# Ordering of the first token tile's final-norm tail inside the hand-synchronised block, with the matching scheduler-managed tail of the second tile

A Trainium2 kernel in Tile, reviewed for correctness before it was run.

## The reference

~~~python
import jax, jax.numpy as jnp
from jax import lax
import numpy as np
D_MODEL = 2048
BATCH = 1
SEQ = 256
DEPTH = 1
D_MIX = D_MODEL
D_GMLP = D_MIX // 2
GMLP_GROUPS = 8
GMLP_GROUP_DIM = D_GMLP // GMLP_GROUPS
GMLP_CHUNK = 128
D_MLSTM = D_MIX - D_GMLP
MLSTM_HEADS = 4
MLSTM_HEAD_DIM = D_MLSTM // MLSTM_HEADS
MLSTM_CHUNK = 128
CONV_WIDTH = 4
PEER_HEADS = 8
PEER_N_KEYS = 128
PEER_N_EXPERTS = PEER_N_KEYS * PEER_N_KEYS
PEER_QUERY_DIM = 256
PEER_HALF_DIM = PEER_QUERY_DIM // 2
PEER_TOPK = 16
PEER_TOKEN_BLOCK = 128
N_MOD = 6
EPS = 1e-6
IN_COLS = 2 * D_GMLP + 4 * D_MLSTM + 2 * MLSTM_HEADS
IN_SPLITS = (D_GMLP, 2 * D_GMLP, 2 * D_GMLP + 2 * D_MLSTM,
             2 * D_GMLP + 3 * D_MLSTM, 2 * D_GMLP + 4 * D_MLSTM)
kernel_name = "hybrid_gmlp_mlstm_peer_block"
def rms_norm(x, gain):
    xf = x.astype(jnp.float32)
    y = xf * lax.rsqrt(jnp.mean(xf * xf, axis=-1, keepdims=True) + EPS)
    return (y * gain.astype(jnp.float32)).astype(x.dtype)
def causal_depthwise_conv(x, w, b):
    y = lax.conv_general_dilated(
        x, w[:, None, :].astype(x.dtype), window_strides=(1,),
        padding=[(CONV_WIDTH - 1, 0)], dimension_numbers=("NWC", "WIO", "NWC"),
        feature_group_count=x.shape[-1])
    return y + b
def gmlp_spatial_gating(u, v, norm_g, w_spatial, b_spatial):
    B, S, _ = u.shape
    nc = S // GMLP_CHUNK
    u = u.reshape(B, nc, GMLP_CHUNK, GMLP_GROUPS, GMLP_GROUP_DIM)
    v = rms_norm(v.reshape(B, nc, GMLP_CHUNK, GMLP_GROUPS, GMLP_GROUP_DIM), norm_g)
    pos = jnp.arange(GMLP_CHUNK)
    causal = pos[:, None] >= pos[None, :]
    w = jnp.where(causal, w_spatial, 0)
    mixed = jnp.einsum("gts,bnsgc->bntgc", w, v) + b_spatial.T[None, None, :, :, None]
    return (u * mixed).reshape(B, S, D_GMLP)
def mlstm_chunkwise(q, k, v, i_pre, log_f):
    out_dtype = v.dtype
    q, k, v = (t.astype(jnp.float32) for t in (q, k, v))
    i_pre, log_f = i_pre.astype(jnp.float32), log_f.astype(jnp.float32)
    B, H, S, d = q.shape
    L = MLSTM_CHUNK
    nc = S // L
    q = q * (d ** -0.5)
    def to_chunks(t):
        return jnp.moveaxis(t.reshape(B, H, nc, L, *t.shape[3:]), 2, 0)
    xs = tuple(to_chunks(t) for t in (q, k, v, i_pre, log_f))
    pos = jnp.arange(L)
    causal = pos[:, None] >= pos[None, :]
    def step(carry, inp):
        C, n, m = carry
        qb, kb, vb, ib, fb = inp
        b = jnp.cumsum(fb, axis=-1)
        log_d = jnp.where(causal, b[..., :, None] - b[..., None, :] + ib[..., None, :], -jnp.inf)
        a = b + m[..., None]
        m_comb = jnp.maximum(a, jnp.max(log_d, axis=-1))
        w_intra = jnp.exp(log_d - m_comb[..., None])
        w_inter = jnp.exp(a - m_comb)
        s = jnp.einsum("bhtd,bhsd->bhts", qb, kb) * w_intra
        num = (jnp.einsum("bhts,bhsd->bhtd", s, vb)
               + w_inter[..., None] * jnp.einsum("bhtd,bhde->bhte", qb, C))
        den = jnp.sum(s, axis=-1) + w_inter * jnp.einsum("bhtd,bhd->bht", qb, n)
        h = num / jnp.maximum(jnp.abs(den), jnp.exp(-m_comb))[..., None]
        b_last = b[..., -1]
        log_w = b_last[..., None] - b + ib
        m_new = jnp.maximum(b_last + m, jnp.max(log_w, axis=-1))
        w_state = jnp.exp(log_w - m_new[..., None])
        decay = jnp.exp(b_last + m - m_new)
        C_new = decay[..., None, None] * C + jnp.einsum("bhs,bhsd,bhse->bhde", w_state, kb, vb)
        n_new = decay[..., None] * n + jnp.einsum("bhs,bhsd->bhd", w_state, kb)
        return (C_new, n_new, m_new), h
    init = (jnp.zeros((B, H, d, d), jnp.float32), jnp.zeros((B, H, d), jnp.float32),
            jnp.zeros((B, H), jnp.float32))
    _, h = lax.scan(step, init, xs)
    return jnp.moveaxis(h, 0, 2).reshape(B, H, S, d).astype(out_dtype)
def peer_ffn(h, w_query, sub_keys_1, sub_keys_2, expert_down, expert_up):
    B, S, D = h.shape
    T = B * S
    x = h.reshape(T, D)
    q = (x @ w_query).reshape(T, PEER_HEADS, 2, PEER_HALF_DIM)
    s1 = jnp.einsum("thc,kc->thk", q[:, :, 0], sub_keys_1)
    s2 = jnp.einsum("thc,kc->thk", q[:, :, 1], sub_keys_2)
    v1, i1 = lax.top_k(s1, PEER_TOPK)
    v2, i2 = lax.top_k(s2, PEER_TOPK)
    cand_s = (v1[..., :, None] + v2[..., None, :]).reshape(T, PEER_HEADS, PEER_TOPK * PEER_TOPK)
    cand_i = (i1[..., :, None] * PEER_N_KEYS + i2[..., None, :]).reshape(T, PEER_HEADS, PEER_TOPK * PEER_TOPK)
    top_s, top_pos = lax.top_k(cand_s, PEER_TOPK)
    idx = jnp.take_along_axis(cand_i, top_pos, axis=-1)
    gates = jax.nn.softmax(top_s.astype(jnp.float32), axis=-1).astype(x.dtype)
    nb = T // PEER_TOKEN_BLOCK
    def expert_block(args):
        xb, ib, gb = args
        u = expert_down[ib]
        act = jax.nn.gelu(jnp.einsum("td,thkd->thk", xb, u), approximate=False)
        return jnp.einsum("thk,thkd->td", gb * act, expert_up[ib])
    y = lax.map(expert_block, (x.reshape(nb, PEER_TOKEN_BLOCK, D),
                               idx.reshape(nb, PEER_TOKEN_BLOCK, PEER_HEADS, PEER_TOPK),
                               gates.reshape(nb, PEER_TOKEN_BLOCK, PEER_HEADS, PEER_TOPK)))
    return y.reshape(B, S, D)
def setup_inputs(seed: int = 0) -> dict:
    key = jax.random.key(seed)
    ks = jax.random.split(key, 24)
    nrm = jax.random.normal
    D, H, dh = D_MODEL, MLSTM_HEADS, MLSTM_HEAD_DIM
    b_gates = jnp.concatenate(
        [0.1 * nrm(ks[6], (DEPTH, H)),
         jnp.linspace(3.0, 6.0, H)[None, :] + 0.1 * nrm(ks[7], (DEPTH, H))], axis=-1)
    return {
        "x": nrm(ks[0], (BATCH, SEQ, D)),
        "c": nrm(ks[1], (BATCH, D)),
        "ada_w": nrm(ks[2], (DEPTH, D, N_MOD * D)) * (0.5 * D ** -0.5),
        "ada_b": 0.02 * nrm(ks[3], (DEPTH, N_MOD * D)),
        "norm_mix_g": 1.0 + 0.02 * nrm(ks[4], (DEPTH, D)),
        "w_in": nrm(ks[5], (DEPTH, D, IN_COLS)) * D ** -0.5,
        "b_gates": b_gates,
        "conv_w": nrm(ks[8], (DEPTH, CONV_WIDTH, 2 * D_MLSTM)) * CONV_WIDTH ** -0.5,
        "conv_b": 0.02 * nrm(ks[9], (DEPTH, 2 * D_MLSTM)),
        "gmlp_norm_g": 1.0 + 0.02 * nrm(ks[10], (DEPTH, GMLP_GROUPS, GMLP_GROUP_DIM)),
        "gmlp_w_spatial": nrm(ks[11], (DEPTH, GMLP_GROUPS, GMLP_CHUNK, GMLP_CHUNK)) * (0.5 * GMLP_CHUNK ** -0.5),
        "gmlp_b_spatial": 1.0 + 0.02 * nrm(ks[12], (DEPTH, GMLP_GROUPS, GMLP_CHUNK)),
        "mlstm_norm_g": 1.0 + 0.02 * nrm(ks[13], (DEPTH, H, dh)),
        "w_out": nrm(ks[14], (DEPTH, D_MIX, D)) * D_MIX ** -0.5,
        "norm_ffn_g": 1.0 + 0.02 * nrm(ks[15], (DEPTH, D)),
        "peer_w_query": nrm(ks[16], (DEPTH, D, PEER_HEADS * PEER_QUERY_DIM)) * D ** -0.5,
        "peer_sub_keys_1": nrm(ks[17], (DEPTH, PEER_N_KEYS, PEER_HALF_DIM)) * PEER_HALF_DIM ** -0.5,
        "peer_sub_keys_2": nrm(ks[18], (DEPTH, PEER_N_KEYS, PEER_HALF_DIM)) * PEER_HALF_DIM ** -0.5,
        "peer_expert_down": nrm(ks[19], (DEPTH, PEER_N_EXPERTS, D)) * D ** -0.5,
        "peer_expert_up": nrm(ks[20], (DEPTH, PEER_N_EXPERTS, D)) * PEER_HEADS ** -0.5,
        "final_norm_g": 1.0 + 0.02 * nrm(ks[21], (D,)),
    }
def reference(x, c, ada_w, ada_b, norm_mix_g, w_in, b_gates, conv_w, conv_b, gmlp_norm_g,
              gmlp_w_spatial, gmlp_b_spatial, mlstm_norm_g, w_out, norm_ffn_g, peer_w_query,
              peer_sub_keys_1, peer_sub_keys_2, peer_expert_down, peer_expert_up, final_norm_g):
    B, S, _ = x.shape
    H, dh = MLSTM_HEADS, MLSTM_HEAD_DIM
    def heads(t):
        return t.reshape(B, S, H, dh).transpose(0, 2, 1, 3)
    for l in range(DEPTH):
        mod = jax.nn.silu(c) @ ada_w[l] + ada_b[l]
        shift_m, scale_m, gate_m, shift_f, scale_f, gate_f = jnp.split(mod[:, None, :], N_MOD, axis=-1)
        h = rms_norm(x, norm_mix_g[l]) * (1 + scale_m) + shift_m
        proj = h @ w_in[l]
        u_g, v_g, qk_m, v_m, o_m, if_m = jnp.split(proj, IN_SPLITS, axis=-1)
        y_g = gmlp_spatial_gating(jax.nn.gelu(u_g, approximate=False),
                                  jax.nn.gelu(v_g, approximate=False),
                                  gmlp_norm_g[l], gmlp_w_spatial[l], gmlp_b_spatial[l])
        qk = jax.nn.silu(causal_depthwise_conv(qk_m, conv_w[l], conv_b[l]))
        q_m, k_m = jnp.split(qk, 2, axis=-1)
        i_pre, f_pre = jnp.split(if_m + b_gates[l], 2, axis=-1)
        log_f = jax.nn.log_sigmoid(f_pre.astype(jnp.float32))
        h_m = mlstm_chunkwise(heads(q_m), heads(k_m), heads(v_m),
                              i_pre.transpose(0, 2, 1), log_f.transpose(0, 2, 1))
        h_m = rms_norm(h_m.transpose(0, 2, 1, 3), mlstm_norm_g[l]) * jax.nn.sigmoid(o_m).reshape(B, S, H, dh)
        y_m = h_m.reshape(B, S, D_MLSTM)
        mix = jnp.concatenate([y_g, y_m], axis=-1) @ w_out[l]
        x = x + gate_m * mix
        h = rms_norm(x, norm_ffn_g[l]) * (1 + scale_f) + shift_f
        x = x + gate_f * peer_ffn(h, peer_w_query[l], peer_sub_keys_1[l], peer_sub_keys_2[l],
                                  peer_expert_down[l], peer_expert_up[l])
    return rms_norm(x, final_norm_g)
_drawn_inputs = setup_inputs
def setup_inputs(seed=0):
    import zlib
    import numpy as np
    out = dict(_drawn_inputs(seed))
    spreads = {}
    factors = {'ada_b': 2.924,
     'norm_mix_g': 8.0,
     'conv_b': 200.0,
     'gmlp_norm_g': 64.0,
     'gmlp_b_spatial': 24.904,
     'mlstm_norm_g': 200.0,
     'norm_ffn_g': 50.392,
     'final_norm_g': 7.368,
     'conv_w': 8.0}
    for name, (base, spread) in spreads.items():
        noise = np.random.default_rng([zlib.crc32(name.encode()), seed]).standard_normal(out[name].shape)
        drawn = base * np.exp(spread * noise) if base else spread * noise
        out[name] = __import__('jax').numpy.asarray(drawn.astype(out[name].dtype))
    for name, factor in factors.items():
        out[name] = (out[name] * factor).astype(out[name].dtype)
    return out
~~~

## The kernel before

This version failed with a data race:

~~~text
RaceCondition: Single-core race (core 0)
READ(yt_13890) without proper synchronization with prior op WRITE(yt_13890) which is DVE instruction #2209, but this READ is only synchronized with DVE instructions through #2205.
Prior Instruction I-18839 : DVE TensorTensor wait:S[s_tl]>=48 out=[dt.float32@yt_13890_set:[[512, 128], [1, 512]]] in=[dt.float32@ps_y00_13829_set:[[512, 128], [1, 512]], dt.float32@tailbuf_13888_set+4096:[[8192, 128], [1, 512]]] op=AluOpType.mult 
Current Instruction I-18840 : DVE TensorTensor out=[dt.float32@tailbuf_13888_set:[[8192, 128], [1, 512]]] in=[dt.float32@tailbuf_13888_set:[[8192, 128], [1, 512]], dt.float32@yt_13890_set:[[512, 128], [1, 512]]] op=AluOpType.add  update:S[s_x]++1
~~~

Parts that the change does not touch are left out, as marked.

~~~python
from contextlib import ExitStack
import concourse.bass as bass
import concourse.tile as tile
from concourse import mybir
from concourse.masks import make_identity
from concourse._compat import with_exitstack
F32 = mybir.dt.float32
F32R = mybir.dt.float32r
BF16 = mybir.dt.bfloat16
U32 = mybir.dt.uint32
I32 = mybir.dt.int32
AF = mybir.ActivationFunctionType
ALU = mybir.AluOpType
AX = mybir.AxisListType
PSUM = bass.MemoryType.PSUM
DRAM = bass.MemoryType.DRAM
P = 128
D = 2048
KT = D // P
T = 256
EPS = 1e-6
NE = 128
NS_E = NE - 1
TOPK = 16
NEG = -3.0e38
BIG = 3.0e4
N_NATIVE_O = 0
BG_RATE = 2.48
TCH = 64
GP = 8
NR, NA, NS, NW = 5, 4, 3, 3
PRE, PRR = 3, 5
AB = 4
TL = 12
ZL = 3
HP = 100
HSPLIT = {2: 0, 4: 1, 6: 0, 8: 1, 12: 0}
R_V, R_O, R_Q, R_U, R_W = 1.0, 1.0, 1.0, 0.5, 1.0
HP2 = 200
@with_exitstack
def block_kernel(ctx: ExitStack, tc: tile.TileContext, I: dict, out: bass.AP):
    nc = tc.nc
    cst = ctx.enter_context(tc.tile_pool(name="cst", bufs=1))
    dr = ctx.enter_context(tc.tile_pool(name="dr", bufs=1, space=DRAM))
    wp = ctx.enter_context(tc.tile_pool(name="wp", bufs=2))
    psp = ctx.enter_context(tc.tile_pool(name="psp", bufs=8, space=PSUM))
    agD = dr.tile([NS_E * P + 1, 2 * T], F32, name="agD")
    agV = agD[0 : NS_E * P, :].rearrange("(i p) c -> p i c", p=P)
    x1D = dr.tile([2, P, D], F32, name="x1D")
    gfD = dr.tile([1, D], F32, name="gfD")
    def bank(name):
        return psp.tile([P, 512], F32, tag="bank", name=name)
    mm = nc.tensor.matmul
    cT = cst.tile([P, KT], F32, name="cT")
    nc.sync.dma_start(cT, I["cT"])
    xp_cm = tc.tile_pool(name="xp", bufs=1, side="right")
    xp = xp_cm.__enter__()
    xT = xp.tile([P, KT, T], F32, name="xT")
    nc.scalar.dma_start(xT, I["xT"])
    adaB = cst.tile([P, 96], F32, name="adaB")
    nc.scalar.dma_start(adaB, I["adaB"])
    gmixT = cst.tile([P, KT], F32, name="gmixT")
    nc.scalar.dma_start(gmixT, I["gmixT"])
    gffnT = cst.tile([P, KT], F32, name="gffnT")
    nc.scalar.dma_start(gffnT, I["gffnT"])
    ident = cst.tile([P, P], F32, name="ident")
    make_identity(nc, ident)
    ones = cst.tile([P, P], F32, name="ones")
    nc.gpsimd.memset(ones, 1.0)
    junk = cst.tile([P, 1], F32, name="junk")
    epst = cst.tile([P, 1], F32, name="epst")
    nc.gpsimd.memset(epst, EPS)
    sT = cst.tile([P, KT], F32, name="sT")
    nc.scalar.activation(sT, cT, AF.Silu)
    shiftM = cst.tile([P, KT], F32, name="shiftM")
    gsM = cst.tile([P, KT], F32, name="gsM")
    gateM = cst.tile([P, KT], F32, name="gateM")
    shiftF = cst.tile([P, KT], F32, name="shiftF")
    gsF = cst.tile([P, KT], F32, name="gsF")
    class Ada:
# ... lines 81 to 83 left out
        def piece(self):
            ncol = self.ncol
            if self.acc is None:
                self.acc = wp.tile([P, 1024], F32, tag="acc", name="acc")
            rp = KT // self.n
            both = self.ncol == 512 and self.i % 2 == 0
            raw = wp.tile([P, 2048], F32, tag="raw" if both else "araw", bufs=3 if both else 2, name="araw")
# ... lines 91 to 108 left out
    def ada_cols(acc, ncol, bcol):
# ... lines 110 to 113 left out
        mod = wp.tile([P, 8], F32, tag="mod", name="mod")
        nc.vector.tensor_tensor(mod[:, :n], ps[:, :n], adaB[:, bcol : bcol + n], op=ALU.add)
        return mod
    def load_raw(src):
        raw = wp.tile([P, 2048], F32, tag="raw", bufs=3, name="raw")
# ... lines 119 to 121 left out
    def load_split(src, slots=None):
        raw = load_raw(src)
        Hs, Ls = [], []
        for q in range(2):
            if slots is None or slots[q] is None:
                H = wp.tile([P, 1024], F32R, tag="H", bufs=3, name="H")
                L = wp.tile([P, 1024], F32R, tag="L", bufs=3, name="L")
            else:
                H, L = slots[q]()
# ... lines 131 to 137 left out
    def gemm_t(src, hT, name, order=tuple(range(KT))):
        H, L = load_split(src)
# ... lines 140 to 162 left out
    def gemm_2(src, hT, name):
        H, L = load_split(src)
# ... lines 165 to 171 left out
    def rstd_bcast(ps, tmp_pool, name):
        sd = tmp_pool.tile([P, T], F32, tag="rstd", name=name + "_sd")
        nc.scalar.activation(sd, ps[:, :T], AF.Sqrt, bias=epst, scale=1.0 / D)
        r = tmp_pool.tile([P, T], F32, tag="rstd", name=name)
# ... lines 176 to 181 left out
    hp = ctx.enter_context(tc.tile_pool(name="hp", bufs=1))
    mx_cm = tc.tile_pool(name="mx", bufs=1)
    mx = mx_cm.__enter__()
    pa_cm = tc.tile_pool(name="pa", bufs=4, reuse_waits="tile")
    pa = pa_cm.__enter__()
    ps_n = bank("ps_n")
    for q in range(4):
        sq = pa.tile([P, 1536], F32, tag="w3", name="sq")[:, :1024].rearrange("p (a b) -> p a b", a=4)
        nc.scalar.activation(sq, xT[:, 4 * q : 4 * q + 4, :], AF.Square)
        for j in range(4):
            mm(ps_n[:, :T], ones, sq[:, j, :], start=(q == 0 and j == 0), stop=(q == 3 and j == 3))
    rstd = rstd_bcast(ps_n, wp, "rstd_m")
    xhat = mx.tile([P, KT, T], F32, tag="b16", name="xhat")
    hT = hp.tile([P, KT, 2, T], F32R, tag="hT", name="hT_m")
# ... lines 196 to 208 left out
    wg = pa.tile([P, KT * 36], F32, tag="wg", bufs=1, name="wg")
    ps_g = bank("ps_gate")
    for kb in range(8):
# ... lines 212 to 217 left out
        for k in (k0, k0 + 1):
            emit_h(hT, k, xhat[:, k, :], xhat[:, k, :], gsM, shiftM)
            w3 = pa.tile([P, 1536], F32, tag="w3", name="w3")
# ... lines 221 to 224 left out
    my_cm = tc.tile_pool(name="my", bufs=1, reuse_waits="tile")
    my = my_cm.__enter__()
    with tc.issue_after(last_dma):
        bgt = mx.tile([36, 1], F32, name="bgt")
        nc.sync.dma_start(bgt, I["bg"])
        convw = mx.tile([P, KT, 4], F32, name="convw")
        nc.sync.dma_start(convw, I["convw"])
        convb = mx.tile([P, KT], F32, name="convb")
        nc.sync.dma_start(convb, I["convb"])
        wsp = mx.tile([P, 8, P], F32, name="wsp")
        nc.sync.dma_start(wsp, I["wspT"])
        bsp = mx.tile([P, 8, P], F32, name="bsp")
        nc.sync.dma_start(bsp, I["bsp"].to_broadcast([P, 8 * P]).rearrange("p (g t) -> p g t", g=8))
        gng = mx.tile([P, 8], F32, name="gng")
        nc.sync.dma_start(gng, I["gng"])
        mng = mx.tile([P, 8], F32, name="mng")
        nc.sync.dma_start(mng, I["mng"])
        sel = mx.tile([4, 4 * P], F32, name="sel")
        nc.sync.dma_start(sel, I["sel"])
        selc = mx.tile([P, 4, 4], F32, name="selc")
# ... lines 245 to 248 left out
    bigm = mx.tile([P, T], F32, name="bigm")
# ... lines 250 to 253 left out
    zer = mx.tile([4, T], F32, name="zer")
    nc.gpsimd.memset(zer, 0.0)
    one4 = mx.tile([4, T], F32, name="one4")
    nc.gpsimd.memset(one4, 1.0)
    pads = []
    for i in range(2):
        pd = mx.tile([P, T + 3], F32, name=f"pad{i}")
# ... lines 261 to 280 left out
    vn = my.tile([P, 2, D], F32, tag="vn", name="vn")
# ... lines 282 to 285 left out
    def rows(name):
        return mx.tile([4, T], F32, name=name)
# ... lines 288 to 301 left out
    mrow = mx.tile([4, T], F32, name="mrow")
# ... lines 303 to 307 left out
    for q in range(4):
        H, L = load_split(I["w_v1"][q])
# ... lines 310 to 323 left out
    gcol = mx.tile([P, 8], F32, name="gcol")
    nc.vector.tensor_copy(gcol, ps_gc[:, 0:8])
    E = []
    for h in range(4):
        psM = bank("psM")
        mm(psM[:, :T], sel[:, h * P : (h + 1) * P], mrow, start=True, stop=True)
        e = my.tile([P, 384], F32, name=f"E{h}")
# ... lines 331 to 336 left out
    for tt in range(2):
        vg = vn[:, tt, 0:1024]
        sq = mx.tile([P, 4, T], F32, tag="sq", bufs=1, name="sqv")
        nc.scalar.activation(sq.rearrange("p a b -> p (a b)"), vg, AF.Square)
        st = mx.tile([P, 8], F32, tag="vst", bufs=4, name="vst")
        nc.vector.tensor_reduce(
            st, sq.rearrange("p a b -> p (a b)").rearrange("p (g c) -> p g c", g=8), axis=AX.X, op=ALU.add
        )
        sd = mx.tile([P, 8], F32, tag="vst", bufs=4, name="vsd")
        nc.scalar.activation(sd, st, AF.Sqrt, bias=epst, scale=1.0 / P)
        rv = mx.tile([P, 8], F32, tag="vst", bufs=4, name="vrv")
# ... lines 348 to 350 left out
    oT = my.tile([P, 8, T], F32, name="oT")
# ... lines 352 to 361 left out
    qk = mx.tile([P, KT, T], F32, tag="b16", name="qk")
    uT = my.tile([P, 8, T], F32, name="uT")
# ... lines 364 to 367 left out
    def conv_tile(ct, ps):
        pd = pads[ct % 2]
        nc.scalar.activation(pd[:, 3 : T + 3], ps[:, :T], AF.Copy)
        a = mx.tile([P, T], F32, tag="cacc", bufs=2, name="cacc")
# ... lines 372 to 380 left out
    def head_(h):
# ... lines 382 to 396 left out
        sq = mx.tile([P, 4, T], F32, tag="sq", bufs=1, name="sqn").rearrange("p a b -> p (a b)")[:, 0:512]
        nc.scalar.activation(sq, pN, AF.Square)
        for ec in range(2):
            mm(
# ... lines 401 to 437 left out
    def u_tile(g):
# ... lines 439 to 449 left out
        t1 = mx.tile([P, 2, P], F32, tag="gtmp", bufs=2, name="gtmp")
# ... lines 451 to 465 left out
    yT = hp.tile([P, KT, 2, T], F32R, tag="hT", name="yT")
# ... lines 467 to 470 left out
    sqa = mx.tile([P, T], F32, name="sqa")
    korder = list(range(8, 16)) + list(range(8))
    for ct in range(KT):
# ... lines 474 to 477 left out
        s = mx.tile([P, T], F32, tag="cacc", bufs=2, name="sqx")
        nc.scalar.activation(s, xk, AF.Square)
        if ct == 0:
            nc.vector.tensor_copy(sqa, s)
# ... lines 482 to 492 left out
    hF = hp.tile([P, KT, 2, T], F32R, tag="hT", name="hT_f")
    k = 0
    for n in (1, 1, 2, 2, 2, 4, 4):
        xh = wp.tile([P, 4, T], F32, tag="acc", name="xh")
# ... lines 497 to 517 left out
    ag = ctx.enter_context(tc.tile_pool(name="ag", bufs=2, reuse_waits="tile"))
    idxU = ag.tile([P, P], U32, bufs=1, name="idxU")
    idxG = ag.tile([P, P], U32, bufs=1, name="idxG")
    flg = ag.tile([1, P + 2], I32, bufs=1, name="flg")
    gl = wp.tile([P, T], F32, tag="rstd", name="gl")
    ex_cm = tc.tile_pool(name="ex", bufs=1, reuse_waits="tile")
    ex = ex_cm.__enter__()
    k1 = ex.tile([P, P], F32, name="k1")
    nc.gpsimd.dma_start(k1, I["k1T"])
    k2 = ex.tile([P, P], F32, name="k2")
    nc.gpsimd.dma_start(k2, I["k2T"])
    iota16 = ex.tile([P, TOPK], F32, name="iota16")
    nc.gpsimd.iota(iota16, pattern=[[1, TOPK]], base=0, channel_multiplier=0, allow_small_or_imprecise_dtypes=True)
    iota2 = ex.tile([P, P, 2], BF16, name="iota2")
    nc.gpsimd.iota(iota2, pattern=[[1, P], [0, 2]], base=0, channel_multiplier=0, allow_small_or_imprecise_dtypes=True)
    i1s = [ex.tile([P, P], F32, name=f"i1s{tt}") for tt in range(2)]
    i2s = [ex.tile([P, P], F32, name=f"i2s{tt}") for tt in range(2)]
    tvs = [ex.tile([P, 8, TOPK], F32, name=f"tvs{tt}") for tt in range(2)]
    sc = []
    def q_copy(ps):
        qs = ex.tile([P, T], F32, tag="qs", bufs=4, name="qs")
        join(qs, ps)
        return qs
    def scores(q1, q2):
# ... lines 542 to 545 left out
        t = ex.tile([P, 4, P], F32, tag="sc", bufs=8, name="sc")
        nc.scalar.activation(t.rearrange("p a b -> p (a b)"), ps, AF.Copy)
        sc.append(t)
    def top16(vals, idx, src, n):
        nc.vector.max(vals[:, 0:8], src)
        nc.vector.max_index(idx[:, 0:8], vals[:, 0:8], src)
        s2 = ex.tile([P, 256], F32, tag="mr", bufs=2, name="mr")[:, :n]
# ... lines 553 to 556 left out
    def topk_a(tt, h):
        v = ex.tile([P, 2, TOPK], F32, tag="tv", bufs=2, name="tv")
        ix = ex.tile([P, 2, TOPK], U32, tag="tix", bufs=2, name="tix")
        for s in range(2):
            top16(v[:, s, :], ix[:, s, :], sc[h][:, 2 * tt + s, :], P)
        ixf = ex.tile([P, 2, TOPK], F32, tag="tixf", bufs=2, name="tixf")
        nc.vector.tensor_copy(ixf, ix)
        st_[(tt, h)] = (v, ixf)
    def topk_b(tt, h):
        v, ixf = st_.pop((tt, h))
        cand = ex.tile([P, TOPK, TOPK], F32, tag="cand", bufs=2, name="cand")
# ... lines 568 to 571 left out
        pos = ex.tile([P, TOPK], U32, tag="pos", bufs=2, name="pos")
        top16(tvs[tt][:, h, :], pos, cand.rearrange("p a b -> p (a b)"), 256)
        ab = ex.tile([P, 2, TOPK], U32, tag="ab", bufs=2, name="ab")
        nc.vector.tensor_scalar(ab[:, 0, :], pos, 4, None, op0=ALU.logical_shift_right)
        nc.vector.tensor_scalar(ab[:, 1, :], pos, 15, None, op0=ALU.bitwise_and)
        abf = ex.tile([P, 2, TOPK], F32, tag="abf", bufs=2, name="abf")
        nc.vector.tensor_copy(abf, ab)
        for s, dst in ((0, i1s[tt]), (1, i2s[tt])):
            oh = ex.tile([P, TOPK, TOPK], F32, tag="oh", bufs=1, name="oh")
# ... lines 581 to 587 left out
    def softmax(tt):
        tv = tvs[tt]
        g = ex.tile([P, 8, TOPK], F32, tag="gate", bufs=2, name="gate")
        nc.vector.tensor_tensor(g, tv, tv[:, :, 0:1].to_broadcast([P, 8, TOPK]), op=ALU.subtract)
        nc.scalar.activation(g, g, AF.Exp)
        sm = ex.tile([P, 8], F32, tag="gsm", bufs=2, name="gsm")
        nc.vector.tensor_reduce(sm, g, axis=AX.X, op=ALU.add)
        rc = ex.tile([P, 8], F32, tag="gsm", bufs=2, name="grc")
# ... lines 596 to 601 left out
        it = ex.tile([P, 2, P], BF16, tag="it", bufs=2, name="it")
        nc.vector.tensor_copy(it, ps[:, 0 : 2 * P].rearrange("p (a b) -> p a b", a=2))
        g3 = ex.tile([P, 3, P], BF16, tag="g3", bufs=2, name="g3")
        r = ex.tile([P, P], F32, tag="gres", bufs=2, name="gres")
# ... lines 606 to 614 left out
    mk = [ex.tile([P, P], F32, name=f"mk{tt}") for tt in range(2)]
    def gate_unit(u):
# ... lines 617 to 622 left out
        for s in range(2):
            o = ex.tile([P, 4, P, 2], BF16, tag=f"oh{s}", bufs=2, name=f"oh{s}")
# ... lines 625 to 627 left out
        for j in range(3):
            o = ex.tile([P, 4, P, 2], BF16, tag=f"oa{j}", bufs=2, name=f"oa{j}")
# ... lines 630 to 632 left out
        if not gp_cm:
            gp_cm.append(tc.tile_pool(name="gp", bufs=1, side="right", reuse_waits="tile"))
            gp_cm.append(gp_cm[0].__enter__())
        if q == 0:
            gch[ch] = gp_cm[1].tile([P, P, TCH], F32, tag="gch", name="gch")
# ... lines 638 to 660 left out
    def gate_mask(ch, part, n):
# ... lines 662 to 667 left out
        else:
            m = ex.tile([P, w], F32, tag="mr", bufs=2, name="mkp")
# ... lines 670 to 674 left out
    def lt(name, k):
        t = ex.tile([P, 4, P], F32, tag="sc", bufs=8, name=name)
        return [t[:, i, :] for i in range(k)]
    V = nc.vector
    def list_a():
# ... lines 680 to 693 left out
        tot = ex.tile([P, 4], F32, tag="lt0", name="tot")
# ... lines 695 to 700 left out
        c = ex.tile([P, 8], F32, tag="lt1", name="cnts")
        V.tensor_copy(c[:, 0:6], ps[:, 0:6])
        pA, pB, pC, nA, nB, nC = (c[:, i : i + 1] for i in range(6))
        d = ex.tile([P, 16], F32, tag="lt2", name="dcol")
        du = ex.tile([P, 4], U32, tag="lt3", name="dcolu")
# ... lines 706 to 711 left out
        kk = ex.tile([P, 4], F32, tag="lt4", name="kcol")
# ... lines 713 to 737 left out
        pu = ex.tile([P, 3, P], U32, tag="sc", bufs=8, name="posu")
# ... lines 739 to 741 left out
        lh = ex.tile([P, 2, P], BF16, tag="it", bufs=2, name="lohi")
        V.tensor_copy(lh, pu[:, 1:3, :])
        ls.update(lh=lh, one=one, kA=kA, kN=kN, kC=kC, kAC=kAC, kB=kB)
    def list_b():
        kA, kN, kC, kAC, kB = (ls[n] for n in ("kA", "kN", "kC", "kAC", "kB"))
        srow = ex.tile([P, P + 1], F32, tag="cand", bufs=2, name="srow")
        nc.gpsimd.iota(srow, pattern=[[1, P + 1]], base=0, channel_multiplier=0, allow_small_or_imprecise_dtypes=True)
        pcol = ex.tile([P, 2], F32, tag="lt5", name="pcol")
        nc.gpsimd.iota(pcol[:, 0:1], pattern=[[0, 1]], base=0, channel_multiplier=1, allow_small_or_imprecise_dtypes=True)
        d = ex.tile([P, 4], F32, tag="lt6", name="dd")
# ... lines 752 to 757 left out
        cmp_ = ex.tile([P, P + 1], F32, tag="mr", bufs=2, name="cmp")
# ... lines 759 to 762 left out
        nb = ex.tile([P, P + 1], F32, tag="mr", bufs=2, name="nb")
# ... lines 764 to 771 left out
        cb = ex.tile([P, P, 2], BF16, name="colblk")
# ... lines 773 to 780 left out
        v1 = ex.tile([P, P], BF16, name="v1")
        nc.gpsimd.iota(v1, pattern=[[1, P]], base=1, channel_multiplier=0, allow_small_or_imprecise_dtypes=True)
        ls.update(cb=cb, v1=v1, pcol=pcol, ps=bank("ps_idx"))
    def list_c(c):
# ... lines 785 to 789 left out
        lo = ex.tile([P, 4, P, 2], BF16, tag="oh0", bufs=2, name="llo")
        V.tensor_tensor(lo, io, bc(lh[:, 0, :]), op=ALU.is_equal)
        hi = ex.tile([P, 4, P, 2], BF16, tag="oh1", bufs=2, name="lhi")
        V.tensor_tensor(hi, cb.unsqueeze(1).to_broadcast([P, 4, P, 2]), bc(lh[:, 1, :]), op=ALU.is_equal)
        hv = ex.tile([P, 4, P, 2], BF16, tag="oa0", bufs=2, name="lhv")
        V.tensor_tensor(hv, hi, bc(v1), op=ALU.mult)
        lv = ex.tile([P, 4, P, 2], BF16, tag="oa1", bufs=2, name="llv")
# ... lines 797 to 815 left out
    def x1_nat(tt):
        xn = wp.tile([P, 2048], F32, tag="araw", bufs=2, name="xn")
# ... lines 818 to 824 left out
    def gate_f(b, acc):
        for c in range(2):
            o = b * 1024 + c * 512
            gb = ex.tile([1, 512], F32, tag="oh0", bufs=2, name="gb")
            nc.gpsimd.dma_start(gb, I["ada_bf"][:, o : o + 512])
            gr_ = ex.tile([1, 512], F32, tag="oh1", bufs=2, name="gr_")
# ... lines 831 to 834 left out
    zrow = ex.tile([1, 2 * T], F32, tag="oh0", bufs=2, name="zrow")
# ... lines 836 to 851 left out
            while n < len(pieces) and n < (i + 1) * len(pieces) // len(work):
                o.append(pieces[n])
                n += 1
        return o + pieces[n:]
    def x1_all():
        x1_nat(0)
        x1_nat(1)
        xp_cm.__exit__(None, None, None)
    bg = [(1, 1.0, x1_all)]
    for h in range(8):
        bg += topk1(0, h)
    bg += [(0, 2.0, lambda: softmax(0))] + units(0)
    bg += mixed(sum((topk1(1, h) for h in range(4)), []), leave(0))
    bg += units(1)
    bg += mixed(sum((topk1(1, h) for h in range(4, 8)), []) + [(0, 2.0, lambda: softmax(1))], leave(1))
    bg += units(2)
    bg += mixed(adas(0) + adas(1), leave(2))
    bg += units(3)
    bg += [(0, 4.5, lambda p=p: gate_mask(3, p, 2)) for p in range(2)]
    bg += [(0, 8.0, list_a)]
    bg += mixed(
        [(0, 5.0, list_b)] + [(0, 2.5, lambda c=c: list_c(c), True) for c in range(16)],
        [(0, 0.0, lambda p=p: gate_store(3, p), True) for p in range(GP)],
    )
    bg += [(0, 2.0, list_d)]
    bgi = 0
    spent = 0.0
    rest = []
    def flush():
        while rest:
            rest.pop(0)()
    def background(step):
        nonlocal bgi, spent
        with tc.issue_after(last_l[0]):
            flush()
        while bgi < len(bg) and bg[bgi][0] < step and spent < BG_RATE * step:
            spent += bg[bgi][1]
            with tc.issue_after(last_l[0]):
                late = bg[bgi][3:]
                if not late:
                    flush()
                r = bg[bgi][2]()
                if late and r:
                    rest.append(r)
            bgi += 1
    step = 0
    for h in range(8):
        if h == 0:
            pq = [bank("ps_q0"), bank("ps_q1")]
            w2 = [load_raw(I["w_q"][i]) for i in range(2)]
            for half in range(2):
                Hs, Ls = [], []
                for i in range(2):
                    H = wp.tile([P, 1024], F32R, tag="H", bufs=3, name="H")
                    L = wp.tile([P, 1024], F32R, tag="L", bufs=3, name="L")
                    r = w2[i][:, half * 1024 : (half + 1) * 1024]
                    nc.scalar.activation(H, r, AF.Copy)
                    nc.vector.tensor_tensor(L, r, H.bitcast(F32), op=ALU.subtract)
                    Hs.append(H)
                    Ls.append(L)
                half_w(pq, Hs, Ls, hF, half)
            qq = [q_copy(p) for p in pq]
            step += 1
        else:
            qq = []
            for i in range(2):
                qq.append(q_copy(gemm_2(I["w_q"][2 * h + i], hF, "ps_q")))
                if i == 0:
                    background(step)
                    step += 1
        scores(*qq)
        background(step)
        step += 1
    R = {}
    def gather(out_, tab, idx, b):
        return nc.gpsimd.indirect_dma_start(
            out_, None, tab, bass.IndirectOffsetOnAxis(ap=idx[:, b : b + 1], axis=0)
        )
    def open_up():
        gp_cm[0].__exit__(None, None, None)
        ex_cm.__exit__(None, None, None)
        up = R["up"] = ctx.enter_context(tc.tile_pool(name="up", bufs=1, reuse_waits="tile"))
        R["raw"] = [wp.tile([P, 2048], F32, tag="araw", bufs=2, name="uraw") for _ in range(2)]
        R["ag"] = [up.tile([P, 2 * T], F32, name=f"agr{i}") for i in range(NA)]
        R["H"] = [up.tile([P, 2048], F32R, name=f"uH{i}") for i in range(NS)]
        R["L"] = [up.tile([P, 2048], F32R, name=f"uL{i}") for i in range(NS)]
        R["WH"] = [up.tile([P, T], F32R, name=f"uWH{i}") for i in range(NW)]
        R["WL"] = [up.tile([P, T], F32R, name=f"uWL{i}") for i in range(NW)]
        R["z"] = up.tile([P, P], BF16, name="zst")
        R["zm"] = up.tile([P, 512], BF16, name="zmv")
        nc.gpsimd.memset(R["z"], 0.0)
        nc.gpsimd.memset(R["zm"], 0.0)
        for b in range(2):
            gather(R["raw"][b], I["up"], idxU, b)
    def split(b, eng_h, eng_l):
        H, L, raw = R["H"][b % NS], R["L"][b % NS], R["raw"][b % NR]
        out_ = []
        for q in range(2):
            c = slice(1024 * q, 1024 * q + 1024)
            out_.append((eng_h.activation(H[:, c], raw[:, c], AF.Copy), None))
            out_[-1] = (out_[-1][0], eng_l.tensor_tensor(L[:, c], raw[:, c], H[:, c].bitcast(F32), op=ALU.subtract))
        return out_
    actg = None
    done_at = NE
    for j in range(NE):
        ps = gemm_2(I["down"][j], hF, "ps_z")
        if j % AB == 0:
            actg = ag.tile([P, AB, T], F32, tag="actg", bufs=2, name="actg")
        z = actg[:, j % AB, :]
        join(z, ps)
        nc.scalar.activation(z, z, AF.Gelu)
        if j < NE - AB and j % AB == AB - 1:
            nc.scalar.dma_start(agV[:, j - AB + 1 : j + 1, 0:T], actg)
        elif NE - AB <= j < NE - 1:
            nc.scalar.dma_start(agV[:, j : j + 1, 0:T], actg[:, j % AB : j % AB + 1, :])
        background(step)
        step += 1
        if bgi == len(bg) and not rest and not R:
            print("background done at", j)
            done_at = j
            open_up()
        if done_at < j and j - done_at in (3, 4):
            split(j - done_at - 3, nc.scalar, nc.vector)
    assert R and done_at + 4 < NE
    up = R["up"]
    dH, dL = load_split(I["up"][NE * P - P : NE * P, :])
    da = up.tile([P, T], F32, name="dact")
    dWH = up.tile([P, T], F32R, name="dWH")
    dWL = up.tile([P, T], F32R, name="dWL")
    with tc.high_priority(offset=HP2):
        nc.vector.tensor_tensor(da, actg[:, (NE - 1) % AB, :], gl, op=ALU.mult)
        nc.scalar.activation(dWH, da, AF.Copy)
        nc.vector.tensor_tensor(dWL, da, dWH.bitcast(F32), op=ALU.subtract)
    ps_y = [[bank(f"ps_y{tt}{c}") for c in range(4)] for tt in range(2)]
    for tt in range(2):
        ts_ = slice(tt * P, (tt + 1) * P)
        for c in range(4):
            cs = slice(512 * (c % 2), 512 * (c % 2) + 512)
            for n, (x, y) in enumerate(((dWH, dH), (dWH, dL), (dWL, dH))):
                mm(ps_y[tt][c], x[:, ts_], y[c // 2][:, cs], start=(n == 0), stop=(n == 2), skip_group_check=True)
    R["raw"] += [wp.tile([P, 2048], F32, tag="raw", bufs=3, name="uraw") for _ in range(3)]
    for b in range(2, PRR):
        gather(R["raw"][b], I["up"], idxU, b)
    for b in range(PRE):
        gather(R["ag"][b], agD, idxG, b)
    for b in range(2):
        a = R["ag"][b]
        nc.vector.tensor_tensor(a[:, 0:T], a[:, 0:T], a[:, T:], op=ALU.mult)
        nc.scalar.activation(R["WH"][b], a[:, 0:T], AF.Copy)
        nc.vector.tensor_tensor(R["WL"][b], a[:, 0:T], R["WH"][b].bitcast(F32), op=ALU.subtract)
    big = hp.tile([P, 8192], F32, tag="hT", name="tailbuf")
    x1n = big[:, 0 : 2 * D].rearrange("p (a d) -> p a d", a=2)
    gfb = big[:, 2 * D : 3 * D]
    fgb = big[:, 3 * D : 4 * D]
    nc.scalar.activation(junk, epst, AF.Sqrt)
    def tail_tiles():
        yt = [up.tile([P, 512], F32, tag="yt", bufs=8, name="yt") for _ in range(4)]
        c = up.tile([P, 8], F32, tag="tcol", bufs=2, name="tcol")
        return yt, c[:, 0:4], c[:, 4:5], c[:, 5:6], c[:, 6:7]
    def norm_in(v, tt, c, t):
        cs = slice(c * 512, (c + 1) * 512)
        x = x1n[:, tt, cs]
        v.tensor_tensor(t, ps_y[tt][c], gfb[:, cs], op=ALU.mult)
        r = v.tensor_tensor(x, x, t, op=ALU.add)
        v.tensor_tensor(t, x, fgb[:, cs], op=ALU.mult)
        return x, r
    yt0, ssq0, s10, sd0, rr0 = tail_tiles()
    ysq = up.tile([P, 512], F32, name="ysq")
    with tc.tile_critical():
        s_raw = [nc.alloc_semaphore(f"s_raw{i}") for i in range(NR)]
        s_ag = [nc.alloc_semaphore(f"s_ag{i}") for i in range(NA)]
        s_h, s_l, s_m, s_wh, s_wl, s_pe = (nc.alloc_semaphore(n) for n in ("s_h", "s_l", "s_m", "s_wh", "s_wl", "s_pe"))
        s_tl, s_x, s_q = (nc.alloc_semaphore(n) for n in ("s_tl", "s_x", "s_q"))
        S0 = 2
        def load_regs(e, lo, n, tag):
            rs = [e.alloc_register(f"r{tag}_{i}") for i in range(n)]
            e.reg_load(rs, flg[0:1, lo : lo + n])
            return rs, [e.snap(r, min_val=0, max_val=P) for r in rs]
        def blocks(e, first, body):
            _, (n,) = load_regs(e, P, 1, "n")
            with ExitStack() as es:
                for b in range(first, NE):
                    es.enter_context(e.If(n > b))
                    body(b)
        with nc.Block() as block:
            @block.gpsimd
            def _(g):
                def body(b):
                    if b >= PRR:
                        if b - NR >= S0:
                            g.wait_ge(s_l, 2 * (b - NR - S0 + 1))
                        gather(R["raw"][b % NR], I["up"], idxU, b).then_inc(s_raw[b % NR], 16)
                    if b - NA >= S0:
                        g.wait_ge(s_wl, b - NA - S0 + 1)
                    gather(R["ag"][b % NA], agD, idxG, b).then_inc(s_ag[b % NA], 16)
                blocks(g, PRE, body)
            @block.sync
            def _(e):
                _, (n,) = load_regs(e, P, 1, "n")
                with e.If(n > TL):
                    e.wait_ge(s_pe, TL)
                e.dma_start(x1n, x1D.rearrange("a p d -> p a d")).then_inc(s_tl, 16)
                e.dma_start(gfb, gfD.to_broadcast([P, D])).then_inc(s_tl, 16)
                e.dma_start(fgb, I["fg"].to_broadcast([P, D])).then_inc(s_tl, 16)
            def nth(b, ring, pre):
                return len([x for x in range(pre, b + 1) if x % ring == b % ring])
            @block.scalar
            def _(a):
                def body(b):
                    if b >= PRR:
                        a.wait_ge(s_raw[b % NR], 16 * nth(b, NR, PRR))
                    if b - NS >= 0:
                        a.wait_ge(s_pe, b - NS + 1)
                    H, raw = R["H"][b % NS], R["raw"][b % NR]
                    for q in range(2):
                        c = slice(1024 * q, 1024 * q + 1024)
                        a.activation(H[:, c], raw[:, c], AF.Copy).then_inc(s_h, 1)
                    a.wait_ge(s_m, b - S0 + 1)
                    a.activation(R["WH"][b % NW], R["ag"][b % NA][:, 0:T], AF.Copy).then_inc(s_wh, 1)
                blocks(a, S0, body)
                for c in range(4):
                    a.wait_ge(s_x, c + 1)
                    a.activation(
                        ysq, x1n[:, 0, c * 512 : (c + 1) * 512], AF.Square, accum_out=ssq0[:, c : c + 1]
                    ).then_inc(s_q, 1)
                a.wait_ge(s_x, 5)
                a.activation(sd0, s10, AF.Sqrt, bias=epst, scale=1.0 / D).then_inc(s_q, 1)
                a.wait_ge(s_x, 6)
                for c in range(4):
                    a.activation(yt0[c], yt0[c], AF.Copy, scale=rr0)
            @block.vector
            def _(v):
                def body(b):
                    if b >= PRE:
                        v.wait_ge(s_ag[b % NA], 16 * nth(b, NA, PRE))
                    g = R["ag"][b % NA]
                    v.tensor_tensor(g[:, 0:T], g[:, 0:T], g[:, T:], op=ALU.mult).then_inc(s_m, 1)
                    H, L, raw = R["H"][b % NS], R["L"][b % NS], R["raw"][b % NR]
                    for q in range(2):
                        c = slice(1024 * q, 1024 * q + 1024)
                        v.wait_ge(s_h, 2 * (b - S0) + q + 1)
                        v.tensor_tensor(L[:, c], raw[:, c], H[:, c].bitcast(F32), op=ALU.subtract).then_inc(s_l, 1)
                    v.wait_ge(s_wh, b - S0 + 1)
                    v.tensor_tensor(
                        R["WL"][b % NW], g[:, 0:T], R["WH"][b % NW].bitcast(F32), op=ALU.subtract
                    ).then_inc(s_wl, 1)
                _, (z,) = load_regs(v, P + 1, 1, "z")
                blocks(v, S0, body)
                def first_done(lo, hi):
                    if hi - lo > 1:
                        mid = (lo + hi) // 2
                        with v.If(z < mid):
                            first_done(lo, mid)
                        with v.Else():
                            first_done(mid, hi)
                    elif lo:
                        v.wait_ge(s_pe, lo)
                first_done(0, NE + 1)
                v.wait_ge(s_tl, 48)
                for c in range(4):
                    norm_in(v, 0, c, yt0[c])[1].then_inc(s_x, 1)
                v.wait_ge(s_q, 4)
                v.tensor_reduce(s10, ssq0, axis=AX.X, op=ALU.add).then_inc(s_x, 1)
                v.wait_ge(s_q, 5)
                v.reciprocal(rr0, sd0).then_inc(s_x, 1)
            @block.tensor
            def _(t):
                GR = 8
                st = {}
                def prods(b, tt):
                    ts_ = slice(tt * P, (tt + 1) * P)
                    wh, wl = R["WH"][b % NW][:, ts_], R["WL"][b % NW][:, ts_]
                    H, L = R["H"][b % NS], R["L"][b % NS]
                    m_ = None
                    for c in range(4):
                        cs = slice(512 * c, 512 * c + 512)
                        for x, y in ((wh, H), (wh, L), (wl, H)):
                            m_ = t.matmul(ps_y[tt][c], x, y[:, cs], start=False, stop=False, skip_group_check=True)
                    return m_
                def body(b):
                    if b % GR == 0:
                        for r in st.get("rs", ()):
                            t.free_register(r)
                        st["rs"], st["f"] = load_regs(t, b, GR, f"f{b}")
                    f = st["f"][b % GR]
                    if b >= S0:
                        t.wait_ge(s_wl, b - S0 + 1)
                    with t.If(f != 2):
                        prods(b, 0)
                    with t.If(f >= 2):
                        prods(b, 1).then_inc(s_pe, 1)
                    with t.Else():
                        t.matmul(
                            ps_y[1][0][:, 0:2], R["z"], R["zm"][:, 0:2], start=False, stop=False, skip_group_check=True
                        ).then_inc(s_pe, 1)
                blocks(t, 0, body)
        nc.clear_and_free_semaphores([*s_raw, *s_ag, s_tl, s_x, s_q, s_h, s_l, s_m, s_wh, s_wl, s_pe])
    for c in range(4):
        nc.sync.dma_start(out[0:P, c * 512 : (c + 1) * 512], yt0[c])
    yt1, ssq1, s11, sd1, rr1 = tail_tiles()
    for c in range(4):
        x, _ = norm_in(nc.vector, 1, c, yt1[c])
        nc.scalar.activation(ysq, x, AF.Square, accum_out=ssq1[:, c : c + 1])
    nc.vector.tensor_reduce(s11, ssq1, axis=AX.X, op=ALU.add)
    nc.scalar.activation(sd1, s11, AF.Sqrt, bias=epst, scale=1.0 / D)
    nc.vector.reciprocal(rr1, sd1)
    for c in range(4):
        if c % 2 == 0:
            nc.vector.tensor_scalar(yt1[c], yt1[c], rr1, None, op0=ALU.mult)
        else:
            nc.scalar.activation(yt1[c], yt1[c], AF.Copy, scale=rr1)
        nc.sync.dma_start(out[P : 2 * P, c * 512 : (c + 1) * 512], yt1[c])
def pack(inp):
    import numpy as np
    a = {k: np.asarray(v) for k, v in inp.items()}
    def cols(v):
        return np.ascontiguousarray(v.reshape(-1, P).T)
    def ctiles(w):
        n = w.shape[1] // P
        return np.ascontiguousarray(w.reshape(KT, P, n, P).transpose(2, 1, 0, 3)).reshape(n, P, KT * P)
    aw, ab = a["ada_w"][0], a["ada_b"][0]
    def ada(groups):
        o = []
        for g in groups:
            w = np.concatenate([aw[:, s:e] for s, e in g], axis=1)
            o.append(w.reshape(KT, P, w.shape[1]).transpose(1, 0, 2))
        return np.ascontiguousarray(np.stack(o))
    def adab(groups):
        return [ab[s:e] for g in groups for s, e in g]
    sm = [[(256 * b, 256 * b + 256), (D + 256 * b, D + 256 * b + 256)] for b in range(8)]
    gm = [[(2 * D + 1024 * b, 2 * D + 1024 * b + 1024)] for b in range(2)]
    sf = [[(3 * D + 512 * b, 3 * D + 512 * b + 512), (4 * D + 512 * b, 4 * D + 512 * b + 512)] for b in range(4)]
    gf = [[(5 * D + 1024 * b, 5 * D + 1024 * b + 1024)] for b in range(2)]
    w = a["w_in"][0]
    gates = np.zeros((D, 36), np.float32)
    gates[:, 0:4] = w[:, 6144:6148]
    gates[:, 32:36] = w[:, 6148:6152]
    bg = np.zeros((36, 1), np.float32)
    bg[0:4, 0] = a["b_gates"][0, 0:4]
    bg[32:36, 0] = a["b_gates"][0, 4:8]
    wv = np.concatenate([w[:, 1024:2048], w[:, 4096:5120]], axis=1).reshape(KT, P, 2048)
    w_ct = np.concatenate([w[:, 2048:4096], w[:, 5120:6144], w[:, 0:1024]], axis=1)
    sel = np.zeros((4, 4, P), np.float32)
    selc = np.zeros((P, 4, 4), np.float32)
    for h in range(4):
        sel[h, h, :] = 1.0
        selc[:, h, h] = 1.0
    c_ = np.ascontiguousarray
    return {
        "cT": cols(a["c"][0]),
        "xT": c_(a["x"][0].T.reshape(KT, P, T).transpose(1, 0, 2)),
        "adaB": cols(np.concatenate(adab(sm) + adab(gm) + adab(sf) + adab(gf))),
        "ada_bf": c_(ab[5 * D :].reshape(1, D)),
        "gmixT": cols(a["norm_mix_g"][0]),
        "gffnT": cols(a["norm_ffn_g"][0]),
        "ada_sm": ada(sm),
        "ada_gm": ada(gm),
        "ada_sf": ada(sf),
        "ada_gf": ada(gf),
        "w_v3": c_(wv[:, :, :1536]),
        "w_v1": c_(wv[:, :, 1536:].reshape(4, 4, P, 512).transpose(0, 2, 1, 3)).reshape(4, P, 2048),
        "w_ct": ctiles(w_ct),
        "w_g": c_(gates.reshape(KT, P, 36).transpose(1, 0, 2)).reshape(P, KT * 36),
        "bg": bg,
        "convw": c_(a["conv_w"][0].reshape(4, KT, P).transpose(2, 1, 0)),
        "convb": cols(a["conv_b"][0]),
        "wspT": c_(a["gmlp_w_spatial"][0].transpose(2, 0, 1)),
        "bsp": c_(a["gmlp_b_spatial"][0].reshape(1, 8 * P)),
        "gng": c_(a["gmlp_norm_g"][0].T),
        "mng": cols(a["mlstm_norm_g"][0].reshape(-1)),
        "sel": sel.reshape(4, 4 * P),
        "selc": selc,
        "w_out": ctiles(np.concatenate([a["w_out"][0][1024:], a["w_out"][0][:1024]])),
        "w_q": ctiles(a["peer_w_query"][0]),
        "k1T": c_(a["peer_sub_keys_1"][0].T),
        "k2T": c_(a["peer_sub_keys_2"][0].T),
        "down": c_(a["peer_expert_down"][0].reshape(NE, P, KT, P).transpose(0, 3, 2, 1)).reshape(NE, P, KT * P),
        "up": c_(a["peer_expert_up"][0]),
        "fg": c_(a["final_norm_g"].reshape(1, D)),
    }
def kernel(**inputs):
    import concourse.bacc as _bacc
    from concourse.bass_utils import run_bass_kernel_spmd as _run
    arrays = pack(inputs)
    nc = _bacc.Bacc("TRN2", target_bir_lowering=False, num_devices=1)
    aps = {
        n: nc.dram_tensor(n, v.shape, mybir.dt.from_np(v.dtype), kind="ExternalInput").ap() for n, v in arrays.items()
    }
    o = nc.dram_tensor("out", (T, D), F32, kind="ExternalOutput").ap()
    with tile.TileContext(nc) as tc:
        block_kernel(tc, aps, o)
    r = _run(nc, [arrays], core_ids=[0])
    return r.results[0]["out"].reshape(1, T, D)
~~~

## The change

The tail computes `x1 + gate_f * y`, the row statistics and the final gain. For the first token tile it runs inside the critical section, so that it overlaps the remaining expert matmuls of the second tile. The change splits `norm_in` into three separately callable steps and runs each step over all four column chunks before the next step begins. Every Vector instruction raises `s_x`, and each dependent step waits for the exact count that its own chunk's predecessor produced. The operations of the three other chunks cover the latency of each self-wait, and the Scalar waits are renumbered to match.

~~~diff
--- before.py
+++ after.py
@@ -1007,15 +1007,16 @@
     def tail_tiles():
         yt = [up.tile([P, 512], F32, tag="yt", bufs=8, name="yt") for _ in range(4)]
         c = up.tile([P, 8], F32, tag="tcol", bufs=2, name="tcol")
         return yt, c[:, 0:4], c[:, 4:5], c[:, 5:6], c[:, 6:7]
-    def norm_in(v, tt, c, t):
+    def norm_in(v, tt, c, t, step):
         cs = slice(c * 512, (c + 1) * 512)
         x = x1n[:, tt, cs]
-        v.tensor_tensor(t, ps_y[tt][c], gfb[:, cs], op=ALU.mult)
-        r = v.tensor_tensor(x, x, t, op=ALU.add)
-        v.tensor_tensor(t, x, fgb[:, cs], op=ALU.mult)
-        return x, r
+        if step == 0:
+            return v.tensor_tensor(t, ps_y[tt][c], gfb[:, cs], op=ALU.mult)
+        if step == 1:
+            return v.tensor_tensor(x, x, t, op=ALU.add)
+        return v.tensor_tensor(t, x, fgb[:, cs], op=ALU.mult)
     yt0, ssq0, s10, sd0, rr0 = tail_tiles()
     ysq = up.tile([P, 512], F32, name="ysq")
     with tc.tile_critical():
         s_raw = [nc.alloc_semaphore(f"s_raw{i}") for i in range(NR)]
@@ -1069,15 +1070,15 @@
                     a.wait_ge(s_m, b - S0 + 1)
                     a.activation(R["WH"][b % NW], R["ag"][b % NA][:, 0:T], AF.Copy).then_inc(s_wh, 1)
                 blocks(a, S0, body)
                 for c in range(4):
-                    a.wait_ge(s_x, c + 1)
+                    a.wait_ge(s_x, 5 + c)
                     a.activation(
                         ysq, x1n[:, 0, c * 512 : (c + 1) * 512], AF.Square, accum_out=ssq0[:, c : c + 1]
                     ).then_inc(s_q, 1)
-                a.wait_ge(s_x, 5)
+                a.wait_ge(s_x, 13)
                 a.activation(sd0, s10, AF.Sqrt, bias=epst, scale=1.0 / D).then_inc(s_q, 1)
-                a.wait_ge(s_x, 6)
+                a.wait_ge(s_x, 14)
                 for c in range(4):
                     a.activation(yt0[c], yt0[c], AF.Copy, scale=rr0)
             @block.vector
             def _(v):
@@ -1107,10 +1108,13 @@
                     elif lo:
                         v.wait_ge(s_pe, lo)
                 first_done(0, NE + 1)
                 v.wait_ge(s_tl, 48)
-                for c in range(4):
-                    norm_in(v, 0, c, yt0[c])[1].then_inc(s_x, 1)
+                for step in range(3):
+                    for c in range(4):
+                        if step:
+                            v.wait_ge(s_x, 4 * step - 3 + c)
+                        norm_in(v, 0, c, yt0[c], step).then_inc(s_x, 1)
                 v.wait_ge(s_q, 4)
                 v.tensor_reduce(s10, ssq0, axis=AX.X, op=ALU.add).then_inc(s_x, 1)
                 v.wait_ge(s_q, 5)
                 v.reciprocal(rr0, sd0).then_inc(s_x, 1)
@@ -1149,10 +1153,14 @@
     for c in range(4):
         nc.sync.dma_start(out[0:P, c * 512 : (c + 1) * 512], yt0[c])
     yt1, ssq1, s11, sd1, rr1 = tail_tiles()
     for c in range(4):
-        x, _ = norm_in(nc.vector, 1, c, yt1[c])
-        nc.scalar.activation(ysq, x, AF.Square, accum_out=ssq1[:, c : c + 1])
+        for step in range(3):
+            norm_in(nc.vector, 1, c, yt1[c], step)
+            if step == 1:
+                nc.scalar.activation(
+                    ysq, x1n[:, 1, c * 512 : (c + 1) * 512], AF.Square, accum_out=ssq1[:, c : c + 1]
+                )
     nc.vector.tensor_reduce(s11, ssq1, axis=AX.X, op=ALU.add)
     nc.scalar.activation(sd1, s11, AF.Sqrt, bias=epst, scale=1.0 / D)
     nc.vector.reciprocal(rr1, sd1)
     for c in range(4):
~~~

## The check

The check is the build for the chip, then a run in the instruction-level simulator with its race detector on. The run must end, and the outputs must be finite and agree with the reference within bounds. The ways it can end:

A. it passes
B. a data race: two accesses to the same memory (SBUF, PSUM or DRAM) that nothing orders, a PSUM bank conflict among them
C. a semaphore race: a wait that different increments can meet, or an increment or clear that is not ordered with a wait and can change what the wait sees
D. deadlock or hang: instructions wait on each other for ever, whether the build finds the cycle, the simulator stops, or the run times out
E. NaN or inf turns up in an output or on the way
F. wrong values: finite, but they differ from the reference by more than the check allows
G. a read of memory that was never written or still holds another tile's data, or an access out of bounds
H. the build refuses the kernel: no space, an operand or instruction that the hardware rules do not allow, or a check of the builder such as low-precision accumulation
I. the chip stops the program with an error

## The review, before the run

**The reported hazard.** The old add read `yt` straight after the multiply that wrote it, on one engine and with no wait. The Trainium skill's VectorE page says that program order does not make such a read safe and that a semaphore does. The new loop raises `s_x` on every step and waits with `v.wait_ge(s_x, 4 * step - 3 + c)`.

**Vector counts.**
- Step 0 produces counts 1 to 4, step 1 produces 5 to 8, and step 2 produces 9 to 12.
- Step 1 of chunk c waits for 1+c, which is the multiply of the same chunk.
- Step 2 waits for 5+c, which is the add of the same chunk. This covers the read of `x`, and both the read and the earlier write of `t` before `t` is overwritten.
- The reduce makes 13 and the reciprocal makes 14. Only Vector raises `s_x`, in order, so each wait has one possible source.

**Scalar counts.**
- `a.wait_ge(s_x, 5 + c)` is the add of chunk c, so `x1n[:, 0, chunk]` is final before Square reads it. Step 2 only reads `x`, so running beside Square is harmless.
- Four Squares raise `s_q` to 4, and the reduce of `ssq0` waits for 4.
- Sqrt waits for `s_x` 13 and raises `s_q` to 5. The reciprocal waits for 5.
- The final Copy waits for 14, which follows all four step-2 writes of `yt0` and the write of `rr0`.
- Each wait depends on work already issued on the other engine or earlier on its own queue, so no cycle exists.

**Inputs of the tail.** `v.wait_ge(s_tl, 48)` equals three DMAs of 16, so all of `x1n`, `gfb` and `fgb` has landed. `first_done` waits for `s_pe` to reach z before `ps_y[0]` is read. Later PE work goes to the `ps_y[1]` banks, the dummy matmul included. The earlier run had already executed the first such multiply cleanly, and chunks 1 to 3 have the same ordering.

**Place of least trust: `ysq`.** Four Scalar Squares overwrite one scratch tile with no wait on each other. The `s_x` waits order them only after Vector. Nothing reads `ysq`, so only a detector that objects to same-engine write-after-write would complain. The accumulating matmuls of `prods` rewrite the same PSUM bank three times running with no wait. They got through the earlier run, although PE may be a special case.

**End of the block.** The four Copies into `yt0` raise nothing. The output DMA and `clear_and_free_semaphores` rely on the exit of `nc.Block` and of the critical section. The final PE writes into `ps_y[1]` rely on the same exit, and the change leaves that structure alone. All of `s_x`, `s_q` and `s_tl` are in the clear list.

**Second tile.** The scheduler derives its dependencies. Square now stands between steps 1 and 2 and reads `x1n[:, 1, ...]` after the add. The slots fit: `yt` has 8 for 4 + 4 tiles and `tcol` has 2 for 2.

**Python scope.** The tail's `for step in range(3)` rebinds the outer `step` only after the last `background(step)`. Inside the vector body it is local. Every caller of `norm_in` fits the new single return value.

**Build.** Operand shapes, dtypes and engines are those of the version that already built and ran as far as the tail. `Copy` with `scale=rr0` is unchanged.

**Numerics.** The operations per element are the same three, followed by the same statistics, so only the order across chunks differs. The remaining value risk is the block sorting behind `flg`. Its code is partly out of view, and no output of the earlier run was compared.

Chances: A 0.74, B 0.13, C 0.02, D 0.02, E 0.01, F 0.05, G 0.01, H 0.01, I 0.01.

Forecast: A.

## The result

The version failed with a data race.

~~~text
RaceCondition: Single-core race (core 0)
WRITE(ysq_13895) without proper synchronization with prior op WRITE(ysq_13895) which is Activation instruction #1315, but this WRITE is only synchronized with Activation instructions through #1314.
Prior Instruction I-16665 : ACT Activation wait:S[s_x]>=5 out=[dt.float32@ysq_13895_set:[[512, 128], [1, 512]], dt.float32@tcol_13894_set:[[8, 128], [1, 1]]] in=[dt.float32@tailbuf_13888_set:[[8192, 128], [1, 512]], 0, 1, 0] func=ActivationFunctionType.Square  update:S[s_q]++1
Current Instruction I-16667 : ACT Activation wait:S[s_x]>=6 out=[dt.float32@ysq_13895_set:[[512, 128], [1, 512]], dt.float32@tcol_13894_set+1:[[8, 128], [1, 1]]] in=[dt.float32@tailbuf_13888_set+512:[[8192, 128], [1, 512]], 0, 1, 0] func=ActivationFunctionType.Square  update:S[s_q]++1
~~~

## The repair

A later version passed the same check. Against the failing version:

~~~diff
--- before.py
+++ after.py
@@ -1066,18 +1066,20 @@
                     H, raw = R["H"][b % NS], R["raw"][b % NR]
                     for q in range(2):
                         c = slice(1024 * q, 1024 * q + 1024)
                         a.activation(H[:, c], raw[:, c], AF.Copy).then_inc(s_h, 1)
                     a.wait_ge(s_m, b - S0 + 1)
                     a.activation(R["WH"][b % NW], R["ag"][b % NA][:, 0:T], AF.Copy).then_inc(s_wh, 1)
                 blocks(a, S0, body)
                 for c in range(4):
                     a.wait_ge(s_x, 5 + c)
+                    if c:
+                        a.wait_ge(s_q, c)
                     a.activation(
                         ysq, x1n[:, 0, c * 512 : (c + 1) * 512], AF.Square, accum_out=ssq0[:, c : c + 1]
                     ).then_inc(s_q, 1)
                 a.wait_ge(s_x, 13)
                 a.activation(sd0, s10, AF.Sqrt, bias=epst, scale=1.0 / D).then_inc(s_q, 1)
                 a.wait_ge(s_x, 14)
                 for c in range(4):
                     a.activation(yt0[c], yt0[c], AF.Copy, scale=rr0)
             @block.vector
~~~

## Why

**The fault.** `ysq` is one scratch tile, made by `ysq = up.tile([P, 512], F32, name="ysq")`. In the Scalar program, four trips of `for c in range(4):` issue `a.activation(ysq, x1n[:, 0, c * 512 : (c + 1) * 512], AF.Square, accum_out=ssq0[:, c : c + 1])`. Each trip writes all 512 columns of `ysq`. The only wait in front of it is `a.wait_ge(s_x, 5 + c)`, and `s_x` is raised by Vector alone.

**How the message arises.** The prior instruction waits for `S[s_x]>=5` and writes `tcol` at offset 0. The current one waits for `S[s_x]>=6`, writes `tcol` at offset 1 and reads `tailbuf` from offset 512. With `5 + c`, `ssq0[:, c : c + 1]` and `c * 512`, these are trips c = 0 and c = 1.

What trip 1 knows of trip 0 must come through `s_x` = 6, which Vector's add of chunk 1 raises. That add waited for `4 * step - 3 + c` = 4 - 3 + 1 = 2, a count of Vector's own. Vector first waits on `s_q` at `v.wait_ge(s_q, 4)`, after all twelve steps. So no value of `s_x` up to 12 carries news that any Square has finished.

The tool says the second write is ordered only behind Activation #1314, while the first Square is #1315. The knowledge up to #1314 plausibly reached Scalar through the block loop, where Vector waits on `s_wh` before it comes to the tail. The message does not say which instruction #1314 is.

**Older than the change.** The previous version had the same four Squares on one `ysq`, with `a.wait_ge(s_x, c + 1)`. Its run stopped at a Vector add. A Square waits for such an add, so that run could not expose the Squares of this tail. The change removed the first race and uncovered the next.

**The repair.** `if c: a.wait_ge(s_q, c)` makes trip c wait until `s_q` has reached c.
- Each Square raises `s_q` by one, and only Scalar raises it. Trips 1, 2 and 3 wait for 1, 2 and 3, so each starts after the previous Square has completed.
- Each added wait names an increment issued earlier on the same queue, so the added waits make no cycle.
- The later counts stay: Vector still sees 4 for the reduce and 5 after Sqrt.

This orders the conflicting writes themselves, so it does not merely hide the report. What it protects is data that nobody reads. A separate scratch tile per chunk would remove the overlap instead (not run).

**What is not involved.** The renumbered waits, the three steps of `norm_in` and the Vector self-waits are unchanged in the passing version. The second tile's Squares also share `ysq`, but lie outside the critical section and needed no edit. The final Copies into `yt0[c]` write four different tiles and needed no waits among themselves. The chained matmuls of `prods`, which return to one bank with no wait between them, also passed.

**What is not settled.** The run stops at its first race. The pairs of trips 1–2 and 2–3 were not reported; by the code they have the same gap.

## On a chip

By the code, the report concerns dead data: no instruction reads `ysq`, and each Square's sum goes to its own column of `ssq0`, so the order of these writes cannot reach the output. The Trainium skill's VectorE page measures same-engine reads after writes as unsafe without a semaphore, but nothing shown measures two ScalarE writes to one SBUF tile.

## The review in hindsight

The review named the cause and chose another letter. It called `ysq` the place of least trust and wrote that four Squares "overwrite one scratch tile with no wait on each other", then gave B only 0.13.

The sentence "only a detector that objects to same-engine write-after-write would complain" was true; the step that went wrong was to treat such a detector as unlikely. The earlier message already showed a detector that checks order within one engine: a DVE read was "only synchronized with DVE instructions through #2205". Program order on an engine gave no credit there, and nothing shown exempted a second write on ScalarE. That the data is dead matters to values, not to a rule about accesses.

The comfort drawn from the matmuls of `prods` was weak, as the review half admits. The Trainium skill's PSUM page says matmuls start and complete in program order, a statement about TensorE and not a licence for ScalarE.

Nor did the earlier run speak for the Squares. It stopped at an add that they wait for.

The counts for `s_x`, `s_q` and `s_tl` were right, and the passing version keeps them.

## What to carry to other kernels

When one race on an engine in a hand-synchronised block is repaired, go through every other pair of instructions on each engine there that touch the same bytes, including two writes to a scratch tile that nobody reads. For each pair off TensorE that has no explicit drain between its two instructions, trace the semaphore wait back and ask whether its increment could only come after the earlier instruction had completed; a count raised by another engine helps only if that engine had itself waited for it, directly or through a further engine. A run that stops at its first race says nothing about code that waits behind it.
